# A change to a kernel

A Trainium2 kernel in raw Bass. Each change is traced through the code before it is run; then its result is given, and at the end why.

## The inputs

From the reference program:

~~~python
D_MODEL = 1024
BATCH = 1
SEQ = 128
DEPTH = 2
DEC_BATCH = 1
DEC_SEQ = 512
PAST_LEN = 128
GRID_W = 64
N_BRANCH = 3
BRANCH_W = D_MODEL // 2
HY_ORDER = 2
HY_WIDTH = BRANCH_W
HY_POS_BANDS = 16
HY_POS_DIM = 1 + 2 * HY_POS_BANDS
HY_FILT_HIDDEN = 64
HY_DECAY_TARGET = 1e-2
HY_FAST_DECAY = 0.3
HY_SLOW_DECAY = 1.5
NA_HEADS = 8
NA_HEAD_DIM = BRANCH_W // NA_HEADS
NA_WIN_ROWS = 8
NA_WIN_COLS = 16
DA_HEADS = 8
DA_HEAD_DIM = BRANCH_W // (2 * DA_HEADS)
DA_V_DIM = 2 * DA_HEAD_DIM
D_FF = -(-(8 * D_MODEL) // (3 * 256)) * 256
IN_W = 3 * HY_WIDTH + 3 * BRANCH_W + 3 * BRANCH_W + N_BRANCH * D_MODEL
ROPE_BASE = 10000.0
EPS = 1e-6
Q_BLOCK = 128
NEG_INF = -1e30
kernel_name = 'hybrid_diffusion_trunk_step'
~~~

The reference program's inputs, by name, type and shape:

~~~text
x_prompt: float32 [1, 128, 1024]
x_sample: float32 [1, 512, 1024]
cache_na_k: float32 [1, 2, 128, 8, 64]
cache_na_v: float32 [1, 2, 128, 8, 64]
cache_da_k: float32 [1, 2, 128, 8, 64]
cache_da_v: float32 [1, 2, 128, 8, 64]
c: float32 [1, 1024]
c_ctx: float32 [1024]
w_ada: float32 [2, 1024, 6144]
b_ada: float32 [2, 6144]
norm_mix: float32 [2, 1024]
norm_ffn: float32 [2, 1024]
w_in: float32 [2, 1024, 7680]
hy_conv_w: float32 [2, 3, 1536]
hy_conv_b: float32 [2, 1536]
hy_filt_w1: float32 [2, 33, 64]
hy_filt_b1: float32 [2, 64]
hy_filt_w2: float32 [2, 64, 64]
hy_filt_b2: float32 [2, 64]
hy_filt_w3: float32 [2, 64, 2048]
hy_filt_freq: float32 [2, 64]
hy_bias: float32 [2, 2, 512]
na_rpb: float32 [2, 8, 15, 31]
da_lambda: float32 [2, 4, 32]
da_subln: float32 [2, 64]
w_lift: float32 [2, 3, 512, 1024]
w_out: float32 [2, 1024, 1024]
w_ffn_in: float32 [2, 1024, 5632]
w_ffn_out: float32 [2, 2816, 1024]
norm_final: float32 [1024]
~~~

## The kernel

This version passes the check below. Parts that the changes do not touch are left out, as marked.

~~~python
import math
from contextlib import ExitStack
import numpy as np
import concourse.bass as bass
from concourse import mybir
F32 = mybir.dt.float32
F32R = mybir.dt.float32r
BF16 = mybir.dt.bfloat16
ALU = mybir.AluOpType
ACT = mybir.ActivationFunctionType
AX = mybir.AxisListType.X
DEPTH = 2
D = 1024
KD = D // 128
C = 128
L = 512
T = C + L
HALF = T // 2
NT = T // 128
BW = 512
KB = BW // 128
HEADS = 8
GW = 64
ROWS = L // GW
# ... lines 25 to 31 left out
NEG = -1e30
DA_SCALE = 32 ** -0.5
TW = T + 2
LAT0 = C + 1
N_UHY, N_NA, N_DA, N_MERGE, N_OUT = 12, 12, 12, 36, 8
N_FIN, N_FOUT = 2 * KFH, KFH
S_UHY = 0
S_NA = S_UHY + N_UHY
S_DA = S_NA + N_NA
S_MERGE = S_DA + N_DA
S_OUT = S_MERGE + N_MERGE
S_FFN = S_OUT + N_OUT
# ... lines 44 to 57 stand in the diff
def build(nc, a):
    ctx = ExitStack()
    with ctx:
        def sem(name):
            return ctx.enter_context(nc.semaphore(name))
        top = [-(-nc.sbuf_base // 32) * 32]
        def keep(name, shape, dt):
            size = int(np.prod(shape[1:])) * (2 if dt == BF16 else 4)
            t = nc.alloc_sbuf_tensor_at(name, list(shape), dt, offset=top[0])
            top[0] += -(-size // 32) * 32
            return t
        x = keep("x", [128, KD, T], F32)
        off_raw = top[0]
        wraw = [keep(f"wraw{i}", [128, KD, 128], F32) for i in range(3)]
        whi = [keep(f"whi{i}", [128, KD, 128], F32R) for i in range(2)]
        wlo = [nc.alloc_sbuf_tensor_at(f"wlo{i}", [128, KD, 128], F32R, offset=off_raw + 4096 * i) for i in range(3)]
        ident = keep("ident", [128, 128], F32)
        identb = keep("identb", [128, 128], BF16)
        ones = keep("ones", [128, 128], F32)
        maskb = keep("maskb", [128, 10, 128], BF16)
        ropec = keep("ropec", [128, L], F32)
        ropes = keep("ropes", [128, L], F32)
        wcol = keep("wcol", [128, W_END], F32)
        pars = keep("pars", [128, DEPTH, P_END], F32)
        reps = keep("reps", [128, DEPTH, R_END], F32)
        nfin = keep("nfin", [128, KD], F32)
        mod = keep("mod", [128, 48, 2], F32)
        amod = keep("amod", [128, 2, KD, 2], F32)
# ... lines 86 to 92 stand in the diff
        coef = keep("coef", [128, 4], F32)
        lamt = keep("lamt", [128, 72], F32)
        ssq = keep("ssq", [128, 40], F32)
        base = top[0]
        def at(name, kib, shape, dt=F32):
            size = int(np.prod(shape[1:])) * (2 if dt == BF16 else 4)
            off = base + int(round(kib * 1024))
            assert off % 4 == 0 and off + size <= nc.sbuf_usable_end, (name, off + size)
            return nc.alloc_sbuf_tensor_at(name, list(shape), dt, offset=off)
# ... lines 102 to 120 left out
        habst = at("habst", 133, [128, BW])
        fw3 = at("fw3", 135, [128, 4, BW])
        fw1 = [at(f"fw1{i}", 143 + 0.625 * i, [FEAT, HID]) for i in range(DEPTH)]
# ... lines 124 to 132 stand in the diff
        rstd = at("rstd", 45, [128, T])
# ... lines 134 to 145 left out
        naq = at("naq", 50.5, [128, KB, T])
        nak = at("nak", 60.5, [128, KB, T])
        yna_hi = at("yna_hi", 50.5, [128, KB, T], F32R)
        yna_lo = at("yna_lo", 60.5, [128, KB, T], F32R)
        nav = at("nav", 71, [128, NT, BW])
# ... lines 151 to 157 stand in the diff
        nap = [at(f"nap{i}", 140 + 2 * i, [128, 512]) for i in range(2)]
        napt = [at(f"napt{i}", 144 + 2 * i, [128, 4, 128]) for i in range(2)]
        daq = at("daq", 71, [128, KB, T])
        dak = at("dak", 81, [128, KB, T])
        yda_hi = at("yda_hi", 71, [128, KB, T], F32R)
        yda_lo = at("yda_lo", 81, [128, KB, T], F32R)
# ... lines 164 to 177 stand in the diff
        macc = [at(f"macc{i}", 96 + 2.5 * i, [128, T]) for i in range(2)]
# ... lines 179 to 183 left out
        PS = ctx.enter_context(nc.psum_tensor("PS", [128, 8, 512], F32))
        PSF = PS[:, :, :].rearrange("p b n -> p (b n)")
        conds = nc.dram_tensor("conds", [128, 2, D], F32, kind="Internal").ap()
        spectra = nc.dram_tensor("spectra", [DEPTH, 2, NT, 128, 3, BW], F32, kind="Internal").ap()
        def pair(p):
            return PS[:, 2 * p:2 * p + 2, 0:HALF]
        def halves(ap):
            return ap.rearrange("p (h n) -> p h n", h=2)
# ... lines 192 to 198 left out
        s_const = sem("consts_in")
# ... lines 200 to 205 stand in the diff
        s_cs = sem("cond_silu")
# ... lines 207 to 219 left out
        s_tab = sem("tables_in")
        ada_in = [[sem(f"ada_in{s}{i}") for i in range(ADA_SLOTS[s])] for s in range(3)]
        ada_used = [sem(f"ada{s}_used") for s in range(3)]
        s_cond = [sem("cond1_in"), sem("cond2_in")]
        s_modr = sem("mod_ready")
        s_sq = sem("squares")
        s_ssa = sem("squares_added")
        s_ss = sem("square_sums")
        s_rt = sem("root")
        s_t = sem("normed")
        s_hi = sem("h_hi")
        s_h = sem("h_ready")
# ... lines 232 to 239 left out
        s_hld = [sem(f"spectrum_in{i}") for i in range(2)]
# ... lines 241 to 246 left out
        s_nqe = sem("na_qk_kept")
# ... lines 248 to 254 stand in the diff
        s_nt = sem("na_probs_turned")
        s_npt = sem("na_pt_ready")
        s_npv = sem("na_pv")
        s_no = sem("na_out_kept")
        s_noT = sem("na_out_turned")
        s_nyhi = sem("yna_hi_done")
        s_yna = sem("yna_done")
        s_dq = sem("da_qk_sum")
        s_dqe = sem("da_qk_raw")
        s_drope = sem("da_rope")
# ... lines 265 to 271 stand in the diff
        s_dm = sem("da_max")
        s_dp = sem("da_probs")
        s_da = sem("da_diff")
        s_dt = sem("da_diff_turned")
        s_dpt = sem("da_pt_ready")
        s_dpv = sem("da_pv")
        s_do = sem("da_out_kept")
# ... lines 279 to 284 left out
        s_ko = sem("cache_k_out")
# ... lines 286 to 299 left out
        s_f = sem("ffn_out_sum")
        s_xf = sem("x_ffn_added")
        s_xo = sem("y_normed")
        per = {s.num: n for n, sems in (
            (1, (s_nv, s_dv, s_lamv, s_lame, s_dss, s_dsr, s_don)), (2, (s_modr, s_ss, s_rt)),
# ... lines 305 to 314 stand in the diff
        def grid(ap):
            return ap.rearrange("p (r b c) -> p b r c", r=ROWS, b=4)
# ... lines 317 to 334 left out
            def ada_load(m):
                j = m % ADA_SLOTS[0]
                if m >= ADA_SLOTS[0]:
                    sp.wait_ge(ada_used[0], m - ADA_SLOTS[0] + 1)
                sp.dma_start(ada[0][j][:, :], a["w_ada"][0, m]).then_inc(ada_in[0][j], 16)
# ... lines 340 to 356 left out
        @block.gpsimd
# ... lines 358 to 368 stand in the diff
            def tiles_of(lay, idx, work, ready=None):
                n = lay * STRIPS + idx
                wh, wl = whi[n % 2], wlo[n % 3]
                pe.wait_ge(w_split, n + 1)
                for t, (kt, hi, lo, p, start, stop, done) in enumerate(work):
                    if ready is not None:
                        pe.wait_ge(s_h, ready + kt + 1)
                    out = pair(p)
                    for m, (w, mv) in enumerate(((wh, hi), (wh, lo), (wl, hi))):
                        for h in range(2):
                            ins = pe.matmul(out[:, h, :], w[:, kt, :], mv[:, h * HALF:(h + 1) * HALF],
                                            start=start and m == 0, stop=stop and m == 2)
                            if t == m == h == 0:
                                ins.then_inc(w_used, 1)
                    if done is not None:
                        ins.then_inc(done, 1)
            def h_work(p, done):
                return [(k, hhi[:, k, :], hlo[:, k, :], p, k == 0, k == KD - 1,
                         done if k == KD - 1 else None) for k in range(KD)]
# ... lines 388 to 478 left out
            for lay in range(DEPTH):
# ... lines 480 to 533 left out
                for n in range(8):
                    if 1 <= n < 4:
                        pe.wait_ge(s_zn, nth(lay, s_zn, 4 + min(2 * n, 4)))
                    if n >= 4:
                        pe.wait_ge(s_nqe, nth(lay, s_nqe, n - 3))
                    tiles_of(lay, S_NA + n, h_work((n + 3) % 4, s_nq))
                pe.wait_ge(s_nqe, nth(lay, s_nqe, 8))
# ... lines 541 to 566 stand in the diff
                    pe.wait_ge(s_np, nth(lay, s_np, n + 1))
# ... lines 568 to 574 stand in the diff
                    qb, h = n // HEADS, n % HEADS
                    pe.wait_ge(s_npt, nth(lay, s_npt, n + 1))
                    if h == 0 and qb >= 2:
                        pe.wait_ge(s_no, nth(lay, s_no, qb - 1))
                    hc = slice(h * 64, (h + 1) * 64)
                    if qb == 0:
                        vs = [nav[:, 0, hc]]
                    else:
# ... lines 583 to 605 stand in the diff
                    if n == 3:
                        pe.wait_ge(s_yna, nth(lay, s_yna, 5))
                    if n >= 4:
                        pe.wait_ge(s_dqe, nth(lay, s_dqe, n - 3))
                    tiles_of(lay, S_DA + n, h_work(n % 4, s_dq))
                pe.wait_ge(s_dqe, nth(lay, s_dqe, 8))
                v_strips(lay, S_DA + 8, s_dv)
# ... lines 613 to 634 stand in the diff
                        pe.wait_ge(s_dpt, nth(lay, s_dpt, n))
                    if n // HEADS:
# ... lines 637 to 639 left out
                    if n >= 1:
                        pe.wait_ge(s_do, nth(lay, s_do, n))
                    pe.transpose(PS[:, 7, 0:128], dp1[n % 2][:, 512:640], ident[:, :]).then_inc(s_dt, 1)
                def da_pv(n):
                    qb, h = n // HEADS, n % HEADS
                    pe.wait_ge(s_dpt, nth(lay, s_dpt, n + 1))
                    hc = slice(h * 64, (h + 1) * 64)
                    vs = [(4, dav[:, 0, hc])] if qb == 0 else \
                        [(i, dav[:, 1 + i, hc]) for i in range(4)] + [(4, dcv[:, hc])]
                    for r, (i, v) in enumerate(vs):
                        ins = pe.matmul(PS[:, 7, 128:192], dpt[n % 2][:, i, :], v,
# ... lines 651 to 664 stand in the diff
                    if qb >= 2:
# ... lines 666 to 719 left out
        def _(act):
            A = nc.scalar.activation
# ... lines 722 to 742 left out
            def ada_load(s, n, lm):
                j = n % ADA_SLOTS[s]
                if n >= ADA_SLOTS[s]:
                    act.wait_ge(ada_used[s], n - ADA_SLOTS[s] + 1)
                act.dma_start(ada[s][j][:, :], a["w_ada"][lm]).then_inc(ada_in[s][j], 16)
# ... lines 748 to 812 left out
            for lay in range(DEPTH):
# ... lines 814 to 816 left out
                for dst, src in ((fcos[:, :, :], a["fcos"]), (fsin[:, :, :], a["fsin"]),
# ... lines 818 to 827 stand in the diff
                    norm_apply(2 * lay, range(KD))
                for b in range(2):
                    for col in (0, LAT0, LAT0 + 1 + L):
# ... lines 831 to 839 stand in the diff
                    r = rawu[n % 2]
                    g = grid(r[:, LAT0 + 1:LAT0 + 1 + L])
                    p0, p1 = pair((n + 3) % 4)[:, 0, :], pair((n + 3) % 4)[:, 1, :]
# ... lines 843 to 846 left out
                    A(g[:, 2:4], p1[:, 64:HALF].rearrange("p (b r c) -> p b r c", b=2, c=BLK),
                      ACT.Copy).then_inc(s_uraw, 1)
                for o in range(2):
                    def load_spectrum(fc):
                        parts = 3 if fc < 2 else 2
                        u = 5 * o + fc
                        if u >= 2:
# ... lines 854 to 861 stand in the diff
                        act.wait_ge(s_ztm, nth(lay, s_ztm, 5 * o + i + 1))
                        A(zt[:, i, :], PS[:, i, :], ACT.Copy).then_inc(s_zt, 1)
                    for fc in range(2, NT):
                        load_spectrum(fc)
                    for c in range(KB):
# ... lines 867 to 870 left out
                        A(ztmp[c % 2][:, 0:T + 1], uhy[:, c, 0:T + 1], ACT.Copy,
                          scale=pars[:, lay, P_HB + 4 * o + c:P_HB + 4 * o + c + 1]).then_inc(s_zb, 1)
                        if o == 1:
# ... lines 874 to 877 left out
                            A(blocks_of(yhy_hi[:, c, C:T]), grid(ztmp[c % 2][:, LAT0:LAT0 + L]), ACT.Copy).then_inc(s_yhi, 1)
                act.wait_ge(s_yhy, nth(lay, s_yhy, 4))
# ... lines 880 to 891 stand in the diff
                act.wait_ge(s_nve, nth(lay, s_nve, 1))
                act.dma_start(a["new_na_v"][lay], nav[:, 0, :]).then_inc(s_ko, 16)
                for n in range(40):
                    qb = n // HEADS
                    nk = 128 * (1 if qb == 0 else len(NA_BLOCKS[qb - 1]) + 1)
# ... lines 897 to 913 stand in the diff
                for n in range(8):
# ... lines 915 to 921 stand in the diff
                for i in range(NT):
                    A(dav[:, i, :], PS[:, i, :], ACT.Copy).then_inc(s_dve, 1)
                act.wait_ge(s_dve, nth(lay, s_dve, 1))
                act.dma_start(a["new_da_v"][lay], dav[:, 0, :]).then_inc(s_ko, 16)
                def da_exp(n):
                    qb, b, q = n // HEADS, 3 * (n % 2), 2 * (n % 2)
# ... lines 928 to 938 stand in the diff
                    act.wait_ge(s_dt, nth(lay, s_dt, n + 1))
                    if n >= 2:
                        act.wait_ge(s_dpv, nth(lay, s_dpv, n - 1))
                    lo = 0 if qb else 512
                    A(dpt[n % 2][:, :, :].rearrange("p i n -> p (i n)")[:, lo:640], PSF[:, 3072 + lo:3072 + 640],
                      ACT.Copy).then_inc(s_dpt, 1)
# ... lines 945 to 996 left out
        def _(dve):
# ... lines 998 to 1019 left out
            def ada_dot(s, n, m):
                j = n % ADA_SLOTS[s]
                dve.wait_ge(ada_in[s][j], 16 * (n // ADA_SLOTS[s] + 1))
                for c in range(2):
                    dve.drain()
                    ins = V.tensor_tensor_reduce(adap[s][:, :], ada[s][j][:, :], cond[s][:, c, :], 1.0, 0.0,
                                                 ALU.mult, ALU.add, mraw[:, 2 * m + c:2 * m + c + 1])
                ins.then_inc(ada_used[s], 1)
            def modulation(lay, m0, m1):
                dve.drain()
                V.tensor_tensor(mod[:, m0:m1, :], mraw[:, 2 * m0:2 * m1].rearrange("p (m s) -> p m s", s=2),
                                pars[:, lay, P_BADA + m0:P_BADA + m1].unsqueeze(2).broadcast_to([128, m1 - m0, 2]),
                                ALU.add)
                dve.drain()
            def norm_scale(lay, w):
                g = pars[:, lay, P_NMIX + 8 * w:P_NMIX + 8 * w + 8].unsqueeze(2).broadcast_to([128, KD, 2])
                V.scalar_tensor_tensor(amod[:, w], mod[:, 24 * w + 8:24 * w + 16, :], 1.0, g,
                                       ALU.add, ALU.mult).then_inc(s_modr, 1)
# ... lines 1038 to 1125 left out
            for lay in range(DEPTH):
                par, linv, rep = pars[:, lay], linvs[:, lay], reps[:, lay]
                norm_apply(2 * lay)
                def fold(c):
                    dve.drain()
# ... lines 1131 to 1138 stand in the diff
                    V.tensor_scalar(u, r[:, 1:T + 2], par[:, P_CW + 12 + n:P_CW + 13 + n],
                                    par[:, P_CB + n:P_CB + n + 1], ALU.mult, ALU.add)
# ... lines 1141 to 1143 left out
                    V.scalar_tensor_tensor(u, r[:, 2:T + 3], par[:, P_CW + 24 + n:P_CW + 25 + n], u,
# ... lines 1145 to 1155 stand in the diff
                        dve.wait_ge(s_z, nth(lay, s_z, u + 1))
                        dve.wait_ge(s_hld[u % 2], nth(lay, s_hld[u % 2], 16 * (u // 2 + 1)))
# ... lines 1158 to 1164 left out
                        V.tensor_tensor(yr[fc][:, 1, :], yt[:, 2, :], yt[:, 3, :], ALU.add).then_inc(s_y, 1)
                    for c in range(KB):
# ... lines 1167 to 1185 left out
                        else:
                            dve.wait_ge(s_yhi, nth(lay, s_yhi, c + 1))
                            V.tensor_tensor(yhy_lo[:, c, 0:C], t[:, 0:C], yhy_hi[:, c, 0:C], ALU.subtract)
                            V.tensor_tensor(blocks_of(yhy_lo[:, c, C:T]), grid(t[:, LAT0:LAT0 + L]),
                                            blocks_of(yhy_hi[:, c, C:T]), ALU.subtract).then_inc(s_yhy, 1)
                V.memset(bexp[:, :, 0:5:4, :], 0.0)
                dve.wait_ge(s_ncache, nth(lay, s_ncache, 48))
                for d in range(3):
# ... lines 1194 to 1201 stand in the diff
                    dve.wait_ge(s_ns, nth(lay, s_ns, n + 1))
                    m = mx[:, n % 2:n % 2 + 1]
# ... lines 1204 to 1220 stand in the diff
                    dve.wait_ge(s_nt, nth(lay, s_nt, n + 1))
# ... lines 1222 to 1248 stand in the diff
                        na_out(n // 8 - 1)
                na_keep(39)
                na_out(4)
                dve.wait_ge(s_ko, nth(lay, s_ko, 16 * 2))
# ... lines 1253 to 1259 stand in the diff
                    V.tensor_tensor(lamt[:, 32 * d:32 * d + 32], lam4[:, 2 * d, :], lam4[:, 2 * d + 1, :], ALU.mult)
                dve.drain()
                V.tensor_reduce(lamt[:, 64:66], lamt[:, 0:64].rearrange("p (a d) -> p a d", a=2), AX,
                                ALU.add).then_inc(s_lamv, 1)
# ... lines 1264 to 1266 left out
                for n in range(8):
                    dst, r = (daq, daq, daq, daq, dak, dak, dak, dak)[n], draw[n % 2]
                    dve.wait_ge(s_dqe, nth(lay, s_dqe, n + 1))
# ... lines 1270 to 1272 left out
                    V.tensor_tensor(dst[:, n % 4, C:T], r[:, C:T], ropec[:, :], ALU.mult)
                    dve.drain()
# ... lines 1275 to 1292 stand in the diff
                    V.reciprocal(rsum2[:, 2 * n:2 * n + 2], sum2[:, 2 * n:2 * n + 2])
                    dve.drain()
                    V.scalar_tensor_tensor(c, sum2[:, 2 * n:2 * n + 1], rsum2[:, 2 * n + 1:2 * n + 2],
# ... lines 1296 to 1304 stand in the diff
                    dve.wait_ge(s_dpv, nth(lay, s_dpv, n + 1))
# ... lines 1306 to 1324 stand in the diff
                dve.drain()
                V.tensor_reduce(ssq[:, :], dosq[:, :, :].rearrange("p t (h d) -> p (t h) d", h=HEADS), AX,
                                ALU.add).then_inc(s_dss, 1)
# ... lines 1328 to 1429 left out
        scale = 2.0 ** (bits - math.ceil(math.log2(rest)))
# ... lines 1431 to 1436 left out
def grid_rows(src):
    return bass.AP(src.tensor, src.offset, [list(src.ap[0]), [31, ROWS], [1, BLK]])
TOKENS = np.arange(L).reshape(ROWS, 4, BLK).transpose(1, 0, 2).reshape(-1)
def constants():
# ... lines 1441 to 1492 left out
    mask = np.zeros((128, 10, 128), f)
    for j, blocks in enumerate(NA_BLOCKS):
        cq = col(j)
        c0 = np.clip(cq - BLK // 2, 0, GW - BLK)
# ... lines 1497 to 1503 stand in the diff
def kernel(**inputs):
# ... lines 1505 to 1516 left out
    def cols(w, c0, k=KD):
# ... lines 1518 to 1556 left out
    for k in ("cache_na_v", "cache_da_v"):
# ... lines 1558 to 1563 stand in the diff
    start = 32 + (7 - p // BLK) * 31 + 15 - p % BLK - BLK
# ... lines 1565 to 1580 left out
    nak, dak = (np.asarray(r[f"out_{k}"]).transpose(0, 3, 2, 1) for k in ("new_na_k", "new_da_k"))
# ... lines 1582 to 1584 left out
~~~

## The check

Each version is built for the chip and then run in the instruction-level simulator with its race detector on. The run must end, and the outputs must be finite and agree with the reference within bounds. A version can fail by a data race, a semaphore race, a deadlock, NaN or inf, wrong values, a read of memory that it has not written, or a refusal by the build. The simulator fills memory that was never written with NaN and refuses most reads of bytes that still belong to an earlier tile.

## Change 1, to the kernel above

~~~diff
--- before.py
+++ after.py
@@ -44,14 +44,15 @@
 STRIPS = S_FFN + 2 * (N_FIN + N_FOUT)
 N_ADA = 6 * KD
 N_ADA1, N_ADA2 = 3 * KD, 5 * KD
-ADA_SLOTS = (2, 4, 4)
+ADA_SLOTS = (2, 3, 4)
 LATE = [[(0, m) for m in range(N_ADA2, N_ADA)] + [(1, m) for m in range(N_ADA2)],
         [(1, m) for m in range(N_ADA2, N_ADA)]]
 LATE0 = [0, len(LATE[0])]
+HI_ON_ACT = range(S_NA + 1, S_NA + N_NA)
 NA_BLOCKS = [[0, 1], [0, 1, 2], [1, 2, 3], [2, 3]]
 NA_BIAS0 = [2, 1, 1, 0]
 MASK0 = [0, 2, 5, 8]
-DA_SPANS = [((512, 640), (896, 1024)), ((0, 640), (896, 1536))]
+DA_MAP = 896
 P_BADA, P_NMIX, P_NFFN, P_CW, P_CB, P_HB, P_END = 0, 48, 56, 64, 100, 112, 120
 R_SUB, R_LAM, R_LI, R_END = 0, 64, 192, 194
 W_LA, W_LB, W_CA, W_CB, W_EPS, W_M0, W_H0, W_END = 0, 1, 2, 3, 4, 5, 9, 11
@@ -86,7 +87,6 @@
         mraw = keep("mraw", [128, 2 * N_ADA], F32)
         linvs = keep("linvs", [128, DEPTH, 16], F32)
         mx = keep("mx", [128, 4], F32)
-        nmx = keep("nmx", [128, 4], F32)
         sums = keep("sums", [128, 2, 40], F32)
         rsum = keep("rsum", [128, 2, 40], F32)
         sum2, rsum2 = (t[:, :, :].rearrange("p a n -> p (a n)") for t in (sums, rsum))
@@ -124,9 +124,9 @@
         fw2 = [at(f"fw2{i}", 143.25 + 0.625 * i, [HID, HID]) for i in range(DEPTH)]
         fvec = [at(f"fvec{i}", 143.5 + 0.625 * i, [HID, 3]) for i in range(DEPTH)]
         ada = [[at(f"ada{s}{i}", k + 4 * i, [128, D]) for i in range(ADA_SLOTS[s])]
-               for s, k in enumerate((144.25, 128.75, 136.5))]
-        cond = [at(f"cond{s}", k, [128, 2, D]) for s, k in enumerate((92, 116.75, 124.5))]
-        adap = [at(f"adap{s}", k, [128, D]) for s, k in enumerate((130.5, 124.75, 132.5))]
+               for s, k in enumerate((144.25, 140, 136.5))]
+        cond = [at(f"cond{s}", k, [128, 2, D]) for s, k in enumerate((92, 81, 124.5))]
+        adap = [at(f"adap{s}", k, [128, D]) for s, k in enumerate((130.5, 97, 132.5))]
         csig = at("csig", 40, [128, 2, D])
         sq = [at(f"sq{i}", 40 + 2.5 * i, [128, T]) for i in range(2)]
         hf = [at(f"hf{i}", 40 + 2.5 * i, [128, T]) for i in range(2)]
@@ -151,7 +151,6 @@
         nao = at("nao", 81, [128, NT, BW])
         ncv = at("ncv", 93, [128, BW])
         nckT = at("nckT", 95, [128, KB, 128])
-        nqz = [at(f"nqz{i}", 97 + i, [128, 2, 128]) for i in range(2)]
         bexp = at("bexp", 111.5, [128, HEADS, 5, 128])
         NRPB = 7 * 31 + 48
         rpbr = at("rpbr", 131.5, [128, HEADS, NRPB])
@@ -164,14 +163,13 @@
         dav = at("dav", 91, [128, NT, BW])
         dao = at("dao", 111.5, [128, NT, BW])
         dcv = at("dcv", 123.5, [128, BW])
-        dckT = at("dckT", 125.5, [128, KB, 128])
-        dqz = [at(f"dqz{i}", 127.5 + 2 * i, [128, 4, 128]) for i in range(2)]
+        dckb = at("dckb", 125.5, [128, KB, 512])
         dp1 = [at(f"dp1{i}", 133.5 + 5 * i, [128, 640]) for i in range(2)]
         dp2 = [at(f"dp2{i}", 136 + 5 * i, [128, 640]) for i in range(2)]
         dpt = [at(f"dpt{i}", 143.5 + 2.5 * i, [128, 5, 128]) for i in range(2)]
         dsw = at("dsw", 143.5, [128, L])
         draw = [at(f"draw{i}", 133.5 + 2.5 * i, [128, T]) for i in range(2)]
-        dosq = at("dosq", 125.5, [128, NT, BW])
+        dosq = at("dosq", 123.5, [128, NT, BW])
         mghi = at("mghi", 111.5, [128, KD, T], F32R)
         mglo = at("mglo", 131.5, [128, KD, T], F32R)
         sig = [at(f"sig{i}", 91 + 2.5 * i, [128, T]) for i in range(2)]
@@ -200,6 +198,7 @@
         s_fpar = sem("filter_params_in")
         s_fw3 = [sem(f"filter_w3_in{i}") for i in range(DEPTH)]
         w_in = [sem(f"strip_in{i}") for i in range(3)]
+        w_hi = sem("strip_hi")
         w_split = sem("strip_split")
         w_used = sem("strip_used")
         s_csig = sem("cond_sigmoid")
@@ -248,7 +247,6 @@
         s_nv = sem("na_v_sum")
         s_nve = sem("na_v_kept")
         s_ncache = sem("na_cache_in")
-        s_nqz = sem("na_queries")
         s_ns = sem("na_scores")
         s_nm = sem("na_max")
         s_np = sem("na_probs")
@@ -265,7 +263,6 @@
         s_dv = sem("da_v_sum")
         s_dve = sem("da_v_kept")
         s_dcache = sem("da_cache_in")
-        s_dqz = sem("da_queries")
         s_lamv = sem("lambda_dots")
         s_lame = sem("lambda_exp")
         s_ds = sem("da_scores")
@@ -305,10 +302,10 @@
             (4, (s_yhi, s_yhy)), (5, (s_nve, s_no, s_noT, s_nyhi, s_yna, s_dve, s_doT, s_dyhi, s_yda)),
             (8, (s_zeo, s_zb, s_zn, s_nq, s_nqe, s_dq, s_dqe, s_drope, s_macc, s_mhi, s_mg, s_o, s_x)),
             (10, (s_ztm, s_zt, s_z, s_y, s_inv)), (12, (s_u, s_uraw, s_uconv)),
-            (16, (s_sq, s_ssa, s_t, s_hi, s_h, s_f, s_xf)), (20, (s_nqz, s_dqz)),
+            (16, (s_sq, s_ssa, s_t, s_hi, s_h, s_f, s_xf)),
             (22, (s_fi, s_silu, s_gact, s_ahi, s_act)), (24, (s_lift, s_lused, s_gate, s_sig)), (32, (s_dcache,)),
-            (40, (s_ns, s_nm, s_np, s_nt, s_npt, s_npv, s_dm, s_dp, s_da, s_dt, s_dpt, s_dpv, s_do)),
-            (48, (s_ncache,)), (64, (s_ko,)), (80, (s_ds, *s_hld)), (112, (s_tab,))) for s in sems}
+            (40, (s_ns, s_nm, s_np, s_nt, s_npt, s_npv, s_ds, s_dm, s_dp, s_da, s_dt, s_dpt, s_dpv, s_do)),
+            (48, (s_ncache,)), (64, (s_ko,)), (80, s_hld), (112, (s_tab,))) for s in sems}
         def nth(lay, s, n):
             return lay * per[s.num] + n
         block = ctx.enter_context(nc.Block())
@@ -358,11 +355,14 @@
         def _(pool):
             for n in range(DEPTH * STRIPS):
                 raw, hi, lo = (w[:, :, :].rearrange("p k n -> p (k n)") for w in (wraw[n % 3], whi[n % 2], wlo[n % 3]))
-                pool.wait_ge(w_in[n % 3], 16 * (n // 3 + 1))
-                if n >= 2:
-                    pool.wait_ge(w_used, n)
-                nc.gpsimd.tensor_scalar(hi, raw, 1.0, None, ALU.mult)
-                pool.drain()
+                if n in HI_ON_ACT:
+                    pool.wait_ge(w_hi, n - HI_ON_ACT.start + 1)
+                else:
+                    pool.wait_ge(w_in[n % 3], 16 * (n // 3 + 1))
+                    if n >= 2:
+                        pool.wait_ge(w_used, n)
+                    nc.gpsimd.tensor_scalar(hi, raw, 1.0, None, ALU.mult)
+                    pool.drain()
                 nc.gpsimd.tensor_tensor(lo, raw, hi, ALU.subtract).then_inc(w_split, 1)
         @block.tensor
         def _(pe):
@@ -541,26 +541,25 @@
                 v_strips(lay, S_NA + 8, s_nv)
                 pe.wait_ge(s_ncache, nth(lay, s_ncache, 48))
                 pe.wait_ge(s_nve, nth(lay, s_nve, 5))
-                def na_scores(n):
-                    qb, h = n // HEADS, n % HEADS
-                    if n >= 2:
-                        pe.wait_ge(s_np, nth(lay, s_np, n - 1))
-                    pe.wait_ge(s_nqz, nth(lay, s_nqz, n // 2 + 1))
-                    ch = h // 2
-                    out = PS[:, n % 2, :]
-                    q = nqz[n // 2 % 2][:, h % 2, :]
-                    if qb == 0:
-                        pe.matmul(out[:, 0:128], q, nak[:, ch, 0:C], start=True, stop=True).then_inc(s_ns, 1)
-                        return
-                    j = qb - 1
-                    b0, nb = NA_BLOCKS[j][0], len(NA_BLOCKS[j])
-                    lat0, cache0 = (128, 0) if j == 3 else (0, nb * 128)
-                    lat = out[:, lat0:lat0 + nb * 128]
-                    pe.matmul(lat, q, nak[:, ch, C + b0 * 128:C + (b0 + nb) * 128],
-                              start=True, stop=False)
-                    pe.matmul(lat, identb[:, :], maskb[:, MASK0[j]:MASK0[j] + nb, :], start=False, stop=True)
-                    pe.matmul(out[:, cache0:cache0 + 128], q, nckT[:, ch, :],
-                              start=True, stop=True).then_inc(s_ns, 1)
+                def na_scores(u):
+                    qb, ch = u // 4, u % 4
+                    heads = [(PS[:, (2 * u + i) % 4, :], slice(64 * i, 64 * i + 64)) for i in range(2)]
+                    if u >= 2:
+                        pe.wait_ge(s_np, nth(lay, s_np, 2 * u - 2))
+                    if qb:
+                        j = qb - 1
+                        b0, nb = NA_BLOCKS[j][0], len(NA_BLOCKS[j])
+                        lat0, cache0 = (128, 0) if j == 3 else (0, nb * 128)
+                        lat, cache = slice(lat0, lat0 + nb * 128), slice(cache0, cache0 + 128)
+                        for out, r in heads:
+                            pe.matmul(out[:, lat], identb[:, :], maskb[:, MASK0[j]:MASK0[j] + nb, :],
+                                      start=True, stop=False)
+                        for out, r in heads:
+                            pe.matmul(out[:, lat], naq[r, ch, qb * 128:qb * 128 + 128],
+                                      nak[r, ch, C + b0 * 128:C + (b0 + nb) * 128], start=False, stop=True)
+                    for out, r in heads:
+                        pe.matmul(out[:, cache] if qb else out[:, 0:128], naq[r, ch, qb * 128:qb * 128 + 128],
+                                  nckT[r, ch, :] if qb else nak[r, ch, 0:C], start=True, stop=True).then_inc(s_ns, 1)
                 def na_turn(n):
                     qb = n // HEADS
                     nk = 1 if qb == 0 else len(NA_BLOCKS[qb - 1]) + 1
@@ -568,7 +567,7 @@
                     if n >= 2:
                         pe.wait_ge(s_npt, nth(lay, s_npt, n - 1))
                     for i in range(nk):
-                        ins = pe.transpose(PS[:, 2 + n % 2, i * 128:(i + 1) * 128],
+                        ins = pe.transpose(PS[:, 4 + n % 2, i * 128:(i + 1) * 128],
                                            nap[n % 2][:, i * 128:(i + 1) * 128], ident[:, :])
                     ins.then_inc(s_nt, 1)
                 def na_pv(n):
@@ -583,23 +582,24 @@
                         vs = [nav[:, 1 + b, hc] for b in NA_BLOCKS[qb - 1]]
                         vs = [ncv[:, hc]] + vs if qb == 4 else vs + [ncv[:, hc]]
                     for i, v in enumerate(vs):
-                        ins = pe.matmul(PS[:, 4 + qb % 2, hc], napt[n % 2][:, i, :], v,
+                        ins = pe.matmul(PS[:, 6 + qb % 2, hc], napt[n % 2][:, i, :], v,
                                         start=(i == 0), stop=(i == len(vs) - 1))
                     ins.then_inc(s_npv, 1)
                 na_scores(0)
                 for n in range(40):
-                    if n + 1 < 40:
-                        na_scores(n + 1)
+                    if n % 2 == 0 and n + 2 < 40:
+                        na_scores(n // 2 + 1)
                     na_turn(n)
                     if n >= 1:
                         na_pv(n - 1)
                 na_pv(39)
+                pe.wait_ge(s_npt, nth(lay, s_npt, 40))
                 for qb in range(NT):
                     pe.wait_ge(s_no, nth(lay, s_no, qb + 1))
                     if qb >= 2:
                         pe.wait_ge(s_yna, nth(lay, s_yna, qb - 1))
                     for c in range(KB):
-                        ins = pe.transpose(PS[:, 6 + qb % 2, c * 128:(c + 1) * 128],
+                        ins = pe.transpose(PS[:, 4 + qb % 2, c * 128:(c + 1) * 128],
                                            nao[:, qb, c * 128:(c + 1) * 128], ident[:, :])
                     ins.then_inc(s_noT, 1)
                 for n in range(8):
@@ -613,22 +613,28 @@
                 pe.wait_ge(s_dcache, nth(lay, s_dcache, 32))
                 pe.wait_ge(s_drope, nth(lay, s_drope, 8))
                 pe.wait_ge(s_dve, nth(lay, s_dve, 5))
-                def da_scores(n, first):
-                    qb, ch = n // HEADS, n % HEADS // 2
-                    b = 3 * (n % 2)
-                    q = [dqz[n // 2 % 2][:, 2 * (n % 2) + m, :] for m in range(2)]
-                    if first:
-                        pe.wait_ge(s_dqz, nth(lay, s_dqz, n // 2 + 1))
-                        if n >= 2:
-                            pe.wait_ge(s_dp, nth(lay, s_dp, n - 1))
-                        for m in range(2):
-                            ins = pe.matmul(PS[:, b + 1, 384 * m:384 * m + 128], q[m],
-                                            dckT[:, ch, :] if qb else dak[:, ch, 0:C], start=True, stop=True)
-                        if qb == 0:
-                            ins.then_inc(s_ds, 2)
-                    if qb:
-                        m = 0 if first else 1
-                        pe.matmul(PS[:, b + 2 * m, :], q[m], dak[:, ch, C:T], start=True, stop=True).then_inc(s_ds, 1)
+                def da_scores(n):
+                    qb, h, b = n // HEADS, n % HEADS, 3 * (n % 2)
+                    ch = h // 2
+                    r1, r2 = (slice(64 * (h % 2) + 32 * m, 64 * (h % 2) + 32 * m + 32) for m in range(2))
+                    q1, q2 = (daq[r, ch, qb * 128:qb * 128 + 128] for r in (r1, r2))
+                    if n >= 2:
+                        pe.wait_ge(s_dp, nth(lay, s_dp, n - 1))
+                    if qb == 0:
+                        pe.matmul(PS[:, b + 1, 0:128], q1, dak[r1, ch, 0:C], start=True, stop=True)
+                        pe.matmul(PS[:, b + 2, 384:512], q2, dak[r2, ch, 0:C], start=True, stop=True).then_inc(s_ds, 1)
+                        return
+                    pe.matmul(PS[:, b, :], q1, dak[r1, ch, C:T], start=True, stop=True)
+                    pe.matmul(PS[:, b + 2, 0:384], q2, dak[r2, ch, C + 128:T], start=True, stop=True)
+                    pe.matmul(PS[:, b + 1, 384:512], q2, dak[r2, ch, C:C + 128], start=True, stop=True)
+                def da_cache_scores(n):
+                    qb, h, b = n // HEADS, n % HEADS, 3 * (n % 2)
+                    if qb == 0:
+                        return
+                    q = daq[:, h // 2, qb * 128:qb * 128 + 128]
+                    k = dckb[:, h // 2, 256 * (h % 2):256 * (h % 2) + 256]
+                    pe.matmul(PS[:, b + 1, 0:128], q, k[:, 0:128], start=True, stop=True)
+                    pe.matmul(PS[:, b + 2, 384:512], q, k[:, 128:256], start=True, stop=True).then_inc(s_ds, 1)
                 def da_turn(n):
                     pe.wait_ge(s_da, nth(lay, s_da, n + 1))
                     if n >= 1:
@@ -651,14 +657,13 @@
                                         start=(r == 0), stop=(r == len(vs) - 1))
                     ins.then_inc(s_dpv, 1)
                 for n in range(2):
-                    da_scores(n, True)
-                    da_scores(n, False)
+                    da_scores(n)
                 for n in range(40):
                     if n + 2 < 40:
-                        da_scores(n + 2, True)
+                        da_scores(n + 2)
                     da_turn(n)
                     if n + 2 < 40:
-                        da_scores(n + 2, False)
+                        da_cache_scores(n + 2)
                     da_pv(n)
                 pe.wait_ge(s_don, nth(lay, s_don, 1))
                 for qb in range(NT):
@@ -818,10 +823,6 @@
                                  (icos[:, :, :], a["icos"]), (isin[:, :, :], a["isin"]), (cctab[:, :], a["cctab"]),
                                  (cstab[:, :], a["cstab"]), (csinv[:, :], a["csinv"])):
                     act.dma_start(dst, src).then_inc(s_tab, 16)
-                if lay == 0:
-                    act.dma_start(cond[1][:, :, :], conds).then_inc(s_cond[0], 16)
-                for k in range(ADA_SLOTS[1] if lay == 0 else 0):
-                    ada_load(1, k, (lay, N_ADA1 + k))
                 if lay:
                     norm_root(2 * lay)
                     act.wait_ge(s_modr, nth(lay, s_modr, 1))
@@ -831,9 +832,6 @@
                         nc.scalar.activation(rawu[b][:, col:col + 1], ones[:, 0:1], ACT.Copy, scale=0.0)
                 act.wait_ge(s_h, nth(lay, s_h, 8))
                 for n in range(12):
-                    if n and lay == 0:
-                        for k in range(2 * n + 2, min(2 * n + 4, N_ADA2 - N_ADA1)):
-                            ada_load(1, k, (lay, N_ADA1 + k))
                     act.wait_ge(s_u, nth(lay, s_u, n + 1))
                     if n >= 2:
                         act.wait_ge(s_uconv, nth(lay, s_uconv, n - 1))
@@ -854,8 +852,6 @@
                             act.wait_ge(s_y, nth(lay, s_y, u - 1))
                         act.dma_start(hld[u % 2][:, 0:parts, :], spectra[lay, o, fc, :, 0:parts, :]).then_inc(
                             s_hld[u % 2], 16)
-                    if o == 0:
-                        act.wait_ge(s_modr, nth(lay, s_modr, 2))
                     load_spectrum(0)
                     load_spectrum(1)
                     for i in range(NT):
@@ -880,12 +876,27 @@
                 act.dma_start(nckT[:, :, :], a["cache_na_k"][lay]).then_inc(s_ncache, 16)
                 act.dma_start(ncv[:, :], a["cache_na_v"][lay]).then_inc(s_ncache, 16)
                 act.dma_start(rpbr[:, :, :], a["rpb"][lay]).then_inc(s_ncache, 16)
+                if lay == 0:
+                    act.dma_start(cond[1][:, :, :], conds).then_inc(s_cond[0], 16)
+                    for k in range(ADA_SLOTS[1]):
+                        ada_load(1, k, (lay, N_ADA1 + k))
+                def strip_hi(n):
+                    if n in HI_ON_ACT:
+                        act.wait_ge(w_in[n % 3], 16 * (n // 3 + 1))
+                        act.wait_ge(w_used, n)
+                        A(whi[n % 2][:, :, :], wraw[n % 3][:, :, :], ACT.Copy).then_inc(w_hi, 1)
                 for n in range(8):
+                    strip_hi(lay * STRIPS + S_NA + n + 1)
                     act.wait_ge(s_nq, nth(lay, s_nq, n + 1))
-                    dst, sc = (naq, 0.125) if n < 4 else (nak, 1.0)
+                    dst, sc = (naq, -0.125) if n < 4 else (nak, 1.0)
                     A(halves(dst[:, n % 4, :]), pair((n + 3) % 4), ACT.Copy, scale=sc).then_inc(s_nqe, 1)
+                    for k in range(2 * n + 3, min(2 * n + 5, N_ADA2 - N_ADA1)):
+                        if lay == 0:
+                            ada_load(1, k, (lay, N_ADA1 + k))
                 act.wait_ge(s_nqe, nth(lay, s_nqe, 8))
                 act.dma_start(a["new_na_k"][lay], nak[:, :, 0:C]).then_inc(s_ko, 16)
+                for n in range(8, N_NA):
+                    strip_hi(lay * STRIPS + S_NA + n + 1)
                 act.wait_ge(s_nv, nth(lay, s_nv, 1))
                 for i in range(NT):
                     A(nav[:, i, :], PS[:, i, :], ACT.Copy).then_inc(s_nve, 1)
@@ -897,17 +908,17 @@
                     act.wait_ge(s_nm, nth(lay, s_nm, n + 1))
                     if qb == 0 and n >= 2:
                         act.wait_ge(s_nt, nth(lay, s_nt, n - 1))
-                    src = PS[:, n % 2, 0:nk] if qb == 0 else nap[n % 2][:, 0:nk]
-                    A(nap[n % 2][:, 0:nk], src, ACT.Exp, bias=nmx[:, n % 2:n % 2 + 1], scale=1.0,
+                    src = PS[:, n % 4, 0:nk] if qb == 0 else nap[n % 2][:, 0:nk]
+                    A(nap[n % 2][:, 0:nk], src, ACT.Exp, bias=mx[:, n % 2:n % 2 + 1], scale=-1.0,
                       accum_out=sums[:, 0, n:n + 1]).then_inc(s_np, 1)
                 act.wait_ge(s_ko, nth(lay, s_ko, 16 * 2))
                 for qb in range(NT):
                     act.wait_ge(s_noT, nth(lay, s_noT, qb + 1))
-                    src = PS[:, 6 + qb % 2, :]
+                    src = PS[:, 4 + qb % 2, :]
                     A(yna_hi[:, :, qb * 128:(qb + 1) * 128], src.rearrange("p (c n) -> p c n", c=KB),
                       ACT.Copy).then_inc(s_nyhi, 1)
                 act.wait_ge(s_yna, nth(lay, s_yna, 5))
-                act.dma_start(dckT[:, :, :], a["cache_da_k"][lay]).then_inc(s_dcache, 16)
+                act.dma_start(dckb[:, :, :], a["cache_da_k"][lay]).then_inc(s_dcache, 16)
                 act.dma_start(dcv[:, :], a["cache_da_v"][lay]).then_inc(s_dcache, 16)
                 act.wait_ge(s_lamv, nth(lay, s_lamv, 1))
                 A(lamt[:, 66:68], lamt[:, 64:66], ACT.Exp).then_inc(s_lame, 1)
@@ -915,7 +926,8 @@
                     act.wait_ge(s_dq, nth(lay, s_dq, n + 1))
                     if n >= 2:
                         act.wait_ge(s_drope, nth(lay, s_drope, n - 1))
-                    A(halves(draw[n % 2][:, :]), pair(n % 4), ACT.Copy).then_inc(s_dqe, 1)
+                    A(halves(draw[n % 2][:, :]), pair(n % 4), ACT.Copy,
+                      scale=-DA_SCALE if n < 4 else 1.0).then_inc(s_dqe, 1)
                 act.wait_ge(s_drope, nth(lay, s_drope, 8))
                 act.dma_start(a["new_da_k"][lay], dak[:, :, 0:C]).then_inc(s_ko, 16)
                 act.wait_ge(s_dv, nth(lay, s_dv, 1))
@@ -928,11 +940,13 @@
                     act.wait_ge(s_dm, nth(lay, s_dm, n + 1))
                     if n >= 2:
                         act.wait_ge(s_dt, nth(lay, s_dt, n - 1))
-                    (lo1, hi1), (lo2, hi2) = DA_SPANS[qb > 0]
-                    A(dp1[n % 2][:, lo1:hi1], PSF[:, 512 * b + lo1:512 * b + hi1], ACT.Exp,
-                      bias=nmx[:, q:q + 1], scale=DA_SCALE, accum_out=sum2[:, 2 * n:2 * n + 1])
-                    A(dp2[n % 2][:, lo2 - 896:hi2 - 896], PSF[:, 512 * b + lo2:512 * b + hi2], ACT.Exp,
-                      bias=nmx[:, q + 1:q + 2], scale=DA_SCALE,
+                    lo = 0 if qb else 512
+                    p0 = 512 * b
+                    A(dp1[n % 2][:, lo:640], PSF[:, p0 + lo:p0 + 640], ACT.Exp,
+                      bias=mx[:, q:q + 1], scale=-1.0, accum_out=sum2[:, 2 * n:2 * n + 1])
+                    p0 += DA_MAP
+                    A(dp2[n % 2][:, lo:640], PSF[:, p0 + lo:p0 + 640], ACT.Exp,
+                      bias=mx[:, q + 1:q + 2], scale=-1.0,
                       accum_out=sum2[:, 2 * n + 1:2 * n + 2]).then_inc(s_dp, 1)
                 def da_keep(n):
                     qb = n // HEADS
@@ -1131,8 +1145,6 @@
                     lo, hi = uhy[:, c, LAT0:LAT0 + 256], uhy[:, c, LAT0 + 511:LAT0 + 255:-1]
                     V.tensor_tensor(zeo[:, c, 0, :], lo, hi, ALU.add)
                     V.tensor_tensor(zeo[:, c, 1, :], lo, hi, ALU.subtract).then_inc(s_zeo, 1)
-                if lay == 0:
-                    dve.wait_ge(s_cond[0], 16)
                 for n in range(12):
                     dve.wait_ge(s_uraw, nth(lay, s_uraw, n + 1))
                     r, u = rawu[n % 2], uhy[:, n, 0:T + 1]
@@ -1145,11 +1157,6 @@
                                            ALU.mult, ALU.add).then_inc(s_uconv, 1)
                     if n < 4:
                         fold(n)
-                    for k in range(2 * n, min(2 * n + 2, N_ADA2 - N_ADA1) if lay == 0 else 0):
-                        ada_dot(1, k, N_ADA1 + k)
-                if lay == 0:
-                    modulation(lay, N_ADA1, N_ADA2)
-                    norm_scale(lay, 1)
                 for o in range(2):
                     for fc in range(NT):
                         u = 5 * o + fc
@@ -1194,8 +1201,8 @@
                     for h in range(HEADS):
                         off = 16 * d
                         src = rpbr[:, h, off:off + 7 * 31 + 16]
-                        V.tensor_copy(bexp[:, h, 1 + d, :].rearrange("p (r c) -> p r c", r=ROWS),
-                                      grid_rows(src))
+                        V.tensor_scalar(bexp[:, h, 1 + d, :].rearrange("p (r c) -> p r c", r=ROWS),
+                                        grid_rows(src), -1.0, None, ALU.mult)
                 dve.drain()
                 def na_max(n):
                     qb, h = n // HEADS, n % HEADS
@@ -1204,17 +1211,15 @@
                     if n >= 2:
                         dve.wait_ge(s_np, nth(lay, s_np, n - 1))
                     if qb == 0:
-                        V.tensor_reduce(m, PS[:, n % 2, 0:128], AX, ALU.max)
+                        V.tensor_reduce(m, PS[:, n % 4, 0:128], AX, ALU.min).then_inc(s_nm, 1)
                     else:
                         if n >= 2:
                             dve.wait_ge(s_nt, nth(lay, s_nt, n - 1))
                         j = qb - 1
                         nk = len(NA_BLOCKS[j]) + 1
-                        V.tensor_tensor_reduce(nap[n % 2][:, 0:nk * 128], PS[:, n % 2, 0:nk * 128],
+                        V.tensor_tensor_reduce(nap[n % 2][:, 0:nk * 128], PS[:, n % 4, 0:nk * 128],
                                                bexp[:, h, NA_BIAS0[j]:NA_BIAS0[j] + nk, :].rearrange("p b n -> p (b n)"),
-                                               1.0, -3e38, ALU.add, ALU.max, m)
-                    dve.drain()
-                    V.tensor_scalar(nmx[:, n % 2:n % 2 + 1], m, -1.0, None, ALU.mult).then_inc(s_nm, 1)
+                                               1.0, 3e38, ALU.add, ALU.min, m).then_inc(s_nm, 1)
                 def na_keep(n):
                     qb = n // HEADS
                     nk = 1 if qb == 0 else len(NA_BLOCKS[qb - 1]) + 1
@@ -1222,27 +1227,23 @@
                     if n >= 2:
                         dve.wait_ge(s_npv, nth(lay, s_npv, n - 1))
                     V.tensor_copy(napt[n % 2][:, 0:nk, :].rearrange("p b n -> p (b n)"),
-                                  PS[:, 2 + n % 2, 0:nk * 128]).then_inc(s_npt, 1)
+                                  PS[:, 4 + n % 2, 0:nk * 128]).then_inc(s_npt, 1)
                 def na_out(qb):
                     dve.wait_ge(s_npv, nth(lay, s_npv, 8 * qb + 8))
                     V.reciprocal(rsum[:, 0, 8 * qb:8 * qb + 8], sums[:, 0, 8 * qb:8 * qb + 8])
                     dve.drain()
                     V.tensor_tensor(nao[:, qb, :].rearrange("p (h d) -> p h d", h=HEADS),
-                                    PS[:, 4 + qb % 2, :].rearrange("p (h d) -> p h d", h=HEADS),
+                                    PS[:, 6 + qb % 2, :].rearrange("p (h d) -> p h d", h=HEADS),
                                     rsum[:, 0, 8 * qb:8 * qb + 8].unsqueeze(2).broadcast_to([128, HEADS, 64]),
                                     ALU.mult).then_inc(s_no, 1)
-                def na_queries(u):
-                    V.tensor_tensor(nqz[u % 2][:, :, :],
-                                    naq[:, u % 4, u // 4 * 128:u // 4 * 128 + 128].unsqueeze(1).broadcast_to([128, 2, 128]),
-                                    wcol[:, W_H0:W_H0 + 2].unsqueeze(2).broadcast_to([128, 2, 128]),
-                                    ALU.mult).then_inc(s_nqz, 1)
-                dve.wait_ge(s_nqe, nth(lay, s_nqe, 4))
-                na_queries(0)
-                na_queries(1)
+                if lay == 0:
+                    dve.wait_ge(s_cond[0], 16)
+                    for k in range(N_ADA2 - N_ADA1):
+                        ada_dot(1, k, N_ADA1 + k)
+                    modulation(lay, N_ADA1, N_ADA2)
+                    norm_scale(lay, 1)
                 for n in range(40):
                     na_max(n)
-                    if n % 2 == 1 and n // 2 + 2 < 20:
-                        na_queries(n // 2 + 2)
                     if n >= 1:
                         na_keep(n - 1)
                     if n >= 8 and n % 8 == 2:
@@ -1253,7 +1254,7 @@
                 for qb in range(NT):
                     dve.wait_ge(s_nyhi, nth(lay, s_nyhi, qb + 1))
                     cols = slice(qb * 128, (qb + 1) * 128)
-                    V.tensor_tensor(yna_lo[:, :, cols], PS[:, 6 + qb % 2, :].rearrange("p (c n) -> p c n", c=KB),
+                    V.tensor_tensor(yna_lo[:, :, cols], PS[:, 4 + qb % 2, :].rearrange("p (c n) -> p c n", c=KB),
                                     yna_hi[:, :, cols], ALU.subtract).then_inc(s_yna, 1)
                 lam4 = rep[:, R_LAM:R_LAM + 128].rearrange("p (a d) -> p a d", a=4)
                 for d in range(2):
@@ -1275,18 +1276,12 @@
                     V.tensor_tensor(dsw[:, :], dsw[:, :], ropes[:, :], ALU.mult)
                     dve.drain()
                     V.tensor_tensor(dst[:, n % 4, C:T], dst[:, n % 4, C:T], dsw[:, :], ALU.add).then_inc(s_drope, 1)
-                def da_queries(u):
-                    V.tensor_tensor(dqz[u % 2][:, :, :],
-                                    daq[:, u % 4, u // 4 * 128:u // 4 * 128 + 128].unsqueeze(1).broadcast_to([128, 4, 128]),
-                                    wcol[:, W_M0:W_M0 + 4].unsqueeze(2).broadcast_to([128, 4, 128]),
-                                    ALU.mult).then_inc(s_dqz, 1)
                 def da_max(n):
-                    b, q = 3 * (n % 2), 2 * (n % 2)
-                    for m, (lo, hi) in enumerate(DA_SPANS[n >= HEADS]):
-                        dve.wait_ge(s_ds, nth(lay, s_ds, 2 * n + m + 1))
-                        V.tensor_reduce(mx[:, q + m:q + m + 1], PSF[:, 512 * b + lo:512 * b + hi], AX, ALU.max)
-                    dve.drain()
-                    V.tensor_scalar(nmx[:, q:q + 2], mx[:, q:q + 2], -DA_SCALE, None, ALU.mult).then_inc(s_dm, 1)
+                    p0, q = 3 * 512 * (n % 2) + (0 if n // HEADS else 512), 2 * (n % 2)
+                    keys = 640 if n // HEADS else 128
+                    dve.wait_ge(s_ds, nth(lay, s_ds, n + 1))
+                    both = PSF[:, p0:p0 + 2 * DA_MAP].rearrange("p (m n) -> p m n", m=2)
+                    V.tensor_reduce(mx[:, q:q + 2], both[:, :, 0:keys], AX, ALU.min).then_inc(s_dm, 1)
                 def da_diff(n):
                     qb, c = n // HEADS, coef[:, n % 2:n % 2 + 1]
                     dve.wait_ge(s_dp, nth(lay, s_dp, n + 1))
@@ -1296,9 +1291,8 @@
                                            lamt[:, 68:69], ALU.mult, ALU.mult)
                     dve.drain()
                     p1, p2 = dp1[n % 2], dp2[n % 2]
-                    if qb:
-                        V.scalar_tensor_tensor(p1[:, 0:512], p2[:, 128:640], c, p1[:, 0:512], ALU.mult, ALU.add)
-                    V.scalar_tensor_tensor(p1[:, 512:640], p2[:, 0:128], c, p1[:, 512:640],
+                    lo = 0 if qb else 512
+                    V.scalar_tensor_tensor(p1[:, lo:640], p2[:, lo:640], c, p1[:, lo:640],
                                            ALU.mult, ALU.add).then_inc(s_da, 1)
                 def da_out(n):
                     qb, h = n // HEADS, n % HEADS
@@ -1306,19 +1300,14 @@
                     V.tensor_scalar(dao[:, qb, 64 * h:64 * h + 64], PS[:, 7, 128:192],
                                     rsum2[:, 2 * n:2 * n + 1], None, ALU.mult).then_inc(s_do, 1)
                 dve.drain()
-                da_queries(0)
-                da_queries(1)
                 da_max(0)
                 da_max(1)
-                da_queries(2)
                 for n in range(40):
                     da_diff(n)
                     if n >= 1:
                         da_out(n - 1)
                     if n + 2 < 40:
                         da_max(n + 2)
-                    if n % 2 == 1 and (n + 5) // 2 < 20:
-                        da_queries((n + 5) // 2)
                 da_out(39)
                 dve.drain()
                 V.tensor_tensor(dosq[:, :, :], dao[:, :, :], dao[:, :, :], ALU.mult)
@@ -1497,7 +1486,7 @@
         for r, b in enumerate(blocks):
             ck = col(b)
             ok = (ck[None, :] >= c0[:, None]) & (ck[None, :] < c0[:, None] + BLK)
-            mask[:, MASK0[j] + r, :] = np.where(ok, 0.0, NEG)
+            mask[:, MASK0[j] + r, :] = np.where(ok, 0.0, -NEG)
     n["maskb"] = mask
     li = [0.8 - 0.6 * math.exp(-0.3 * l) for l in range(DEPTH)]
     return n, li
@@ -1558,6 +1547,10 @@
         n[k] = g[k][0].reshape(DEPTH, 128, BW)
     for k in ("cache_na_k", "cache_da_k"):
         n[k] = g[k][0].reshape(DEPTH, 128, KB, 128).transpose(0, 3, 2, 1)
+    apart = np.zeros((DEPTH, 4, 32, KB, 4, 128), np.float32)
+    for m in range(4):
+        apart[:, m, :, :, m] = n["cache_da_k"][:, 32 * m:32 * m + 32]
+    n["cache_da_k"] = apart.reshape(DEPTH, 128, KB, 512)
     flat = g["na_rpb"].reshape(DEPTH, HEADS, 15 * 31)
     flat = np.pad(flat, ((0, 0), (0, 0), (32, 64)))
     p = np.arange(128)
~~~

### Trace

1. Hunks in order.
- Constants: `ADA_SLOTS` becomes (2, 3, 4); `HI_ON_ACT` is strips 13..23; `DA_SPANS` gives way to `DA_MAP = 896`.
- SBUF: `nmx`, `nqz`, `dqz` and `dckT` go. `ada[1]` moves to 140, `cond[1]` to 81, `adap[1]` to 97, `dckb` (8 KiB) to 125.5, `dosq` to 123.5.
- Semaphores: `w_hi` is added, `s_nqz` and `s_dqz` are removed, and `s_ds` now counts 40.
- Pool: the hi half of strips 13..23 moves to ScalarE.
- PE, neighbourhood attention: scores in pairs over banks 0..3, turns in banks 4/5, PV in banks 6/7, output transposes in banks 4/5.
- PE, differential attention: 32-row slices, new bank layout, separate `da_cache_scores`.
- ACT: modulation loads move after the convolution; signs are flipped; `strip_hi` is added; exps use `mx` with scale -1.
- DVE: min replaces max; the query builders go; `ada_dot(1, ...)` moves in front of the attention loop.
- Host: mask sign flipped, `cache_da_k` spread over four blocks.

2. Strip split. `strip_hi(lay * STRIPS + S_NA + n + 1)` gives 13..20 in the first loop and 21..24 in the second; 24 is filtered out and layer 1 never matches. The count is 11, and Pool waits for `n - 13 + 1`. Does ACT block PE? At trip n ACT needs `w_used` 13 + n, the start of strip 12 + n. That strip needs a split whose hi half ACT made one trip earlier, and `s_nqe` n - 3, also made earlier. The last, strip 23, waits for strip 22 to start, which needs `s_nqe` 8, already given. No cycle. `w_used >= n` means strip n - 1 has begun, so strip n - 2 has finished reading `whi[n % 2]`. `wlo` shares bytes with `wraw`; Pool writes it only after `w_hi`, hence after ACT's read.

3. Modulation. Three first loads, then `range(2n+3, min(2n+5, 16))`: 3,4; 5,6; ...; 15 at n = 6; nothing at n = 7. All 16 are loaded. Load 3 waits for `ada_used` 1, from DVE's dot 0, which needs only `s_cond` and `ada_in`. DVE gets there after `s_ncache`, with no wait on `s_nqe`. No deadlock.

4. Bytes. `ada[1]` covers 140..152, clear of `rpbr` (131.5 + 8480 bytes, under 139.8). `nap` and `napt` share it, but `na_max` comes after the dots on DVE and ACT's exp waits for `s_nm`. `cond[1]` at 81..89 lies under `nao`, which DVE writes later. `adap[1]` ends at 101. What used 81..89 and 97..101 in the convolution is left out; the loads follow ACT's wait for `s_yhy` 4.

5. Signs. `naq` has -0.125, bias is multiplied by -1, mask is +1e30, the reduction is min, and exp(-s + min) is the softmax numerator. The 3e38 seed suits min. `nak` keeps scale 1.0 for its output. Differential queries carry `-DA_SCALE`, keys 1.0. These agree.

6. Neighbourhood scores, banks. Head n uses bank n % 4. At u = 2 PE waits for `s_np` 2, so heads 0 and 1 have left banks 0 and 1; at u = 19 it waits for 36, so heads 34 and 35 are done. Can two row tiles meet in a bank? Even heads use rows 0..63 and even banks, odd heads rows 64..127 and odd banks. The Trainium skill warns of different row tiles in one bank; here each bank sees one row tile besides the full-height mask matmul. The mask group closes before the cache group's start clears the bits.

7. Progress of that loop. `na_scores(1)` goes out at n = 0, `na_scores(2)` at n = 2 and `na_scores(19)` at n = 36. `na_pv(n - 1)` needs `na_keep(n - 1)`, which follows `na_max(n)`, whose scores were issued by trip n. That runs through to 39.

8. Output transposes. `PS[:, 4 + qb % 2, ...]` follows the added wait for `s_npt` 40, so the last `na_keep` read of bank 5 is over. For qb = 2, 3, 4 PE waits for `s_yna` 1, 2, 3. After the last transposes the reads of qb = 3 (bank 5) and qb = 4 (bank 4) by ACT (`yna_hi`) and DVE (`yna_lo`) are still not awaited by PE.

9. What does PE write next? The query strips: `tiles_of(lay, S_DA + n, h_work(n % 4, s_dq))`. `pair(p)` is banks 2p and 2p + 1, so n = 0 takes banks 0,1, n = 1 takes 2,3, and n = 2 takes 4,5. The guard is the untouched `if n == 3: pe.wait_ge(s_yna, nth(lay, s_yna, 5))`. It suited transposes in banks 6/7, which are pair 3. The transposes now sit in pair 2, written one trip before the guard.

10. Does anything else order trip n = 2 after those reads? Its `tiles_of` waits only for `w_split` (27 in layer 0). Strip 26 is not in `HI_ON_ACT`, so Pool makes it from `w_in` and `w_used`, which depend on loads and PE itself. The `s_dqe` wait starts at n = 4. Nothing printed leads from `s_nyhi` 4, 5 or `s_yna` 4, 5 to PE's first matmul into bank 4. Two strips of matmuls pass in between, which makes late reads unlikely in time but is no order. The skill asks for a semaphore guard per bank and quadrant between engines.

11. Differential scores, briefly. Map 1 is at 512b..512b+640, map 2 at +896..+1536: bank b, b+1 columns 0:128, then b+1 columns 384:512 and bank b+2. The four matmuls match, and the largest view end is 2048 + 1792 = 3840, under 4096. The `r1` and `r2` tiles go to different banks. `dckb` holds zeros outside each 32-row block, so the full-height cache matmul picks one map. `s_ds` rises once per head. `dckb` ends at 133.5, where `dp1` starts; `dosq` covers dead `dcv` and `dckb`.

12. Weighing. Deadlock, space and arithmetic close on the printed lines. The stale guard does not: PE overwrites banks 4 and 5 while ACT and DVE reads of the turned attention output are unordered with it. It occurs in layer 0 on every run as a missing order, so a detector working by ordering should report it even when timing separates the accesses. The forecast is a data race on PSUM.

Verdict before the run: it fails with a data race (chance of passing: 6 in 100).

### Result

The version failed with a data race.

~~~text
PsumBankConflict: PSUM bank conflict (core 0): PE WRITE(PS) and the earlier DVE READ(PS) both use PSUM bank 4, partitions 0-31, and nothing orders them: the earlier instruction is DVE instruction #678 and engine PE is only synchronized with DVE instructions through #676.
Prior Instruction I-23387 : DVE TensorTensor wait:S[yna_hi_done]>=5 out=[dt.float32r@yna_lo_155_set+512:[[2560, 128], [640, 4], [1, 128]]] in=[dt.float32@PS_set+2048:[[4096, 128], [1, 512]], dt.float32r@yna_hi_154_set+512:[[2560, 128], [640, 4], [1, 128]]] op=AluOpType.subtract  update:S[yna_done]++1
Current Instruction I-4610 :  PE Matmult wait:S[strip_split]>=27 out=[dt.float32@PS_set+2048:[[4096, 128], [1, 320]]] in=[dt.float32r@hhi_78_set:[[5120, 128], [1, 320]], dt.float32r@whi0_53_set:[[1024, 128], [1, 128]]] start_tensor_calc=True stop_tensor_calc=False tile_size=(128, 128) tile_position=(0, 0)  update:S[strip_used]++1
~~~

## Trying a fix

Steps 9 and 10 found it: DVE #678, waiting for `yna_hi_done` 5, is the qb = 4 subtract reading bank 4. PE's matmul behind `strip_split` 27 is DA strip n = 2, synchronized only through #676. The `s_yna` 5 wait must precede that strip.

~~~diff
--- before.py
+++ after.py
@@ -604,5 +604,5 @@
                     ins.then_inc(s_noT, 1)
                 for n in range(8):
-                    if n == 3:
+                    if n == 2:
                         pe.wait_ge(s_yna, nth(lay, s_yna, 5))
                     if n >= 4:
~~~

With the wait at n = 2, both DVE subtracts and, through `s_nyhi`, both ACT copies precede any write to banks 4 and 5. Trips 0 and 1 use banks 0..3, whose last reads `s_npt` 40 covers; banks 6 and 7 are covered by `s_no` 5. The five `s_yna` increments need no later PE strip, so no cycle arises. The rewritten differential attention and layer 1 have not yet been shown to pass, and may hide a fault. Chance of passing: 85 in 100.

The patched version passed the check.

The run confirms that waiting for `s_yna` 5 before strip n = 2 is enough under the check, in both layers; the patched version was not run on a chip. The patch cures the fault and adds no needless order, since bank 4 needs the fifth count. It gives up the overlap of that one strip with the last output reads. Trip n = 3 stays covered, by the same wait and by `s_no` 5. All of the change is kept.

## Why change 1 failed

The deciding rule is the one on the Trainium skill's PSUM page: guard PSUM between engines by bank and quadrant. In the passing kernel the output transposes used banks 6 and 7. These are pair 3, first written at n = 3, behind the wait.

On a chip an overlap raises an error and an early write spoils the data; how likely the timing makes this is not run.

The trace in hindsight. Steps 8 to 10 decided it.

One slip is in step 2: "a split whose hi half ACT made one trip earlier" fails at n = 0, since strip 12 lies outside `HI_ON_ACT` (13..23) and Pool makes it; the absence of a cycle still holds.

Another is in step 11: "The four matmuls match" miscounts, since for qb > 0 `da_scores` issues three and `da_cache_scores` two; all five do match the layout. Step 4 left the earlier use of 81..89 and 97..101 to unprinted lines. Step 10's remark that late reads are unlikely in time is a guess. The patched version, with the same placements, shows that the simulator objects neither to those nor to the score layouts.

To carry over. When a change moves a PSUM result to other banks, find the next writer of the new banks and check that some wait orders that write after the last read of the result. The wait that guarded the old banks may come too late in the loop for the new ones.
